# A change to a kernel

A Trainium2 kernel in raw Bass. Each change is traced through the code before it is run; then its result is given, and at the end why.

## The inputs

From the reference program:

~~~python
D_MODEL = 1024
BATCH = 1
SEQ = 512
DEPTH = 1
HEAD_DIM = 64
N_MIX_HEADS = D_MODEL // HEAD_DIM
HEADS_PER_MIXER = N_MIX_HEADS // 4
GROUP_WIDTH = HEADS_PER_MIXER * HEAD_DIM
Q_BLOCK = 128
MOBA_BLOCK = 256
MOBA_TOPK = 3
MLA_Q_RANK = D_MODEL // 4
MLA_KV_RANK = D_MODEL // 8
MLA_NOPE = HEAD_DIM
MLA_ROPE = HEAD_DIM // 2
MLA_V = HEAD_DIM
ROPE_THETA = 10000.0
DILATED_BRANCHES = ((128, 1), (512, 4), (2048, 16))
SWA_WINDOW = 128
SWA_KV_HEADS = 2
SWA_KV_WIDTH = SWA_KV_HEADS * HEAD_DIM
D_FF = 4 * D_MODEL
EPS = 1e-6
NEG = -1e30
COL_WIDTHS = (GROUP_WIDTH, GROUP_WIDTH, GROUP_WIDTH,
              MLA_Q_RANK, MLA_KV_RANK, MLA_ROPE,
              GROUP_WIDTH, GROUP_WIDTH, GROUP_WIDTH,
              GROUP_WIDTH, SWA_KV_WIDTH, SWA_KV_WIDTH)
IN_COLS = sum(COL_WIDTHS)
DEPTH_2 = 2
GRID_W = 64
CTX_LEN = 256
N_MIXERS = 4
NEG_INF = -1e30
F32 = jnp.float32
HY_ORDER = 2
HY_SHORT = 3
HY_EMB = 33
HY_FFN = 64
HY_FAST_DECAY = 0.3
HY_SLOW_DECAY = 1.5
SW_HQ = 16
def setup_inputs(seed=0):
    out = dict(first_inputs(seed))
    for name, value in second_inputs(seed + 1).items():
        if name != "x":
            out[name + "_2"] = value
    return out
def setup_inputs(seed=0):
    import zlib
    import numpy as np
    out = dict(_drawn_inputs(seed))
    spreads = {}
    factors = {'moba_q_g': 8.0,
     'moba_k_g': 8.0,
     'mla_qlat_g': 6.769,
     'mla_kvlat_g': 4.285,
     'mla_q_g': 6.448,
     'mla_k_g': 6.579,
     'dil_q_g': 8.0,
     'dil_k_g': 8.0,
     'swa_q_g': 8.0,
     'swa_k_g': 8.0,
     'swa_sinks': 200.0,
     'group_out_g': 3.55,
     'mlp_norm_g': 3.678,
     'ctx_2': 4.925,
     'ada_b_2': 3.053,
     'norm1_w_2': 8.0,
     'norm2_w_2': 40.684,
     'final_norm_w_2': 24.833,
     'hy_b_in_2': 7.391,
     'hy_short_b_2': 6.934,
     'hy_ffn_b1_2': 3.607,
     'hy_sin_freq_2': 8.0,
     'hy_b_out_2': 64.0,
     'sw_sink_2': 8.0,
     'c_ctx_2': 2.953}
    for name, (base, spread) in spreads.items():
        noise = np.random.default_rng([zlib.crc32(name.encode()), seed]).standard_normal(out[name].shape)
        drawn = base * np.exp(spread * noise) if base else spread * noise
        out[name] = jnp.asarray(drawn.astype(out[name].dtype))
    for name, factor in factors.items():
        out[name] = (out[name] * factor).astype(out[name].dtype)
    return out
~~~

## The kernel

This version passes the check below. Parts that the changes do not touch are left out, as marked.

~~~python
from contextlib import ExitStack
import numpy as np
import concourse.bass as bass
from concourse import mybir
ALU = mybir.AluOpType
ACT = mybir.ActivationFunctionType
F32 = mybir.dt.float32
F32R = mybir.dt.float32r
AX_X = mybir.AxisListType.X
P = 128
D = 1024
KD = D // P
SEQ = 512
CTX = 256
TOK = SEQ + CTX
LT, CT = SEQ // P, CTX // P
# ... lines 17 to 19 left out
HD = 64
IN_COLS = 2464
HEADS = 4
MLA_DIM = 96
N_EXP = 16
CAP_L, CAP_C = 2 * SEQ // N_EXP, 2 * CTX // N_EXP
NS = 3
# ... lines 27 to 34 left out
VEC_ROWS = [
# ... lines 36 to 48 left out
        self.handle = handle
        self.base = 0
    def at(self, n):
        return n + self.base
class Link:
    def __init__(self, eng, signal, start=0):
        self.eng, self.counter, self.start, self.n = eng, signal, start, 0
# ... lines 56 to 62 left out
        self.core, self.name = core, f"{name}{core.stages}"
        self.mem = ExitStack()
        self.used = []
    def sb(self, name, shape, dt=F32):
        return self.mem.enter_context(self.core.nc.sbuf_tensor(f"{self.name}_{name}", shape, dt))
    def ps(self, name, banks=1):
        return self.mem.enter_context(self.core.nc.psum_tensor(f"{self.name}_{name}", [P, banks * 512], F32))
    def counter(self, name, total):
        s = self.core.counter(name)
        self.used.append((s, total))
        return s
# ... lines 74 to 81 left out
class Core:
    def __init__(self, nc, ins, consts, ctx):
        self.nc, self.ins, self.consts, self.ctx = nc, ins, consts, ctx
        self.counters = {}
        self.stages = 0
        sb = lambda n, s: ctx.enter_context(nc.sbuf_tensor(n, s, F32))
# ... lines 88 to 95 left out
        self.freed = self.counter("ring_freed")
        self.chunks = []
        self.issued = 0
        self.reserved = 0
        self.used = 0
    def counter(self, name):
        if name not in self.counters:
            self.counters[name] = Counter(self.ctx.enter_context(self.nc.semaphore(name)))
        return self.counters[name]
    def col(self, name, i=0, n=None):
        at, size = VEC_AT[name]
        return self.vec[:, at + i:at + i + (size - i if n is None else n)]
    def slot(self, n):
        return self.ring[n % NS]
# ... lines 110 to 116 left out
        for dst, src in place(self.slot(n)):
# ... lines 118 to 137 left out
def by_k(slot, width=CW, k=KD):
    return slot[:, 0:k * width].rearrange("p (k n) -> p k n", k=k)
MOD_CHUNKS = 24
def modulation_stage(core):
    nc = core.nc
    n0 = core.used
    Q = 4
    with Stage(core, "mod") as st:
# ... lines 146 to 160 left out
        with st.run() as block:
# ... lines 162 to 187 left out
            def _(pe):
# ... lines 189 to 197 left out
                for r in range(MOD_CHUNKS):
# ... lines 199 to 201 left out
                    for k in range(KD):
                        q = slice(32 * (k % Q), 32 * (k % Q + 1))
                        last = nc.tensor.matmul(pr[r % 2][q, :], c_cols[:, k, :], by_k(core.slot(n0 + r))[:, k, :], start=(k < Q), stop=(k >= KD - Q),
                                                tile_position=(0, 32 * (k % Q)))
# ... lines 206 to 220 left out
def norm_stage(core, name, streams, dst=None):
    nc = core.nc
    x, h = core.x, core.h
    with Stage(core, name) as st:
# ... lines 225 to 230 left out
        odd = st.sb("odd", [P, 2, width])
# ... lines 232 to 287 left out
def product_stage(core, name, widths, tokens, tiles, move, by, take, then=None):
# ... lines 289 to 396 left out
def residual_stage(core, name, gate=None):
# ... lines 398 to 417 left out
def down_stage(core, u):
# ... lines 419 to 424 left out
    with Stage(core, "down") as st:
# ... lines 426 to 435 left out
        def raw(n):
            f, half = n // 2, n % 2
            return by_k(core.slot(n0 + f // 4), D, 4)[:, f % 4, half * CW:(half + 1) * CW]
        with st.run() as block:
# ... lines 440 to 449 left out
            def _(pe):
                for n in range(pieces):
                    f, half = n // 2, n % 2
# ... lines 453 to 462 left out
            def _(act):
                for n in range(pieces):
                    f, half = n // 2, n % 2
# ... lines 466 to 475 left out
            def _(dve):
                for n in range(pieces):
                    f, half = n // 2, n % 2
# ... lines 479 to 482 left out
                    nc.vector.tensor_tensor(w_lo[:, n % B, :], raw(n), w_hi[:, n % B, :], ALU.subtract).then_inc(w_low.handle, 1)
# ... lines 484 to 486 left out
def rms_rows(nc, act, squares, x, scratch, signal):
    nc.scalar.activation(scratch, x, ACT.Square).then_inc(signal.handle, 1)
# ... lines 489 to 501 left out
        at, offs = 0, []
        for _, heads, _ in spans:
# ... lines 504 to 535 left out
def mla_stage(core, cols, q, kf, ukv):
    nc, ins = core.nc, core.ins
    with Stage(core, "mla") as st:
# ... lines 539 to 542 left out
        lat = st.sb("lat", [P, 3, SEQ])
# ... lines 544 to 547 left out
        pl = [st.ps(f"pl{i}") for i in range(3)]
# ... lines 549 to 563 left out
        with st.run() as block:
# ... lines 565 to 573 left out
            def _(pe):
# ... lines 575 to 580 left out
                for t in range(LT):
# ... lines 582 to 587 left out
                    nc.tensor.matmul(pk[t % 2][:], lat[:, 2, t * P:(t + 1) * P], uk[:], start=True, stop=True).then_inc(up_k.handle, 1)
            @block.scalar
            def _(act):
                for t in range(LT):
                    act.wait_ge(up_k.handle, up_k.at(t + 1))
                    nc.scalar.copy(ukv[:, t, :], pk[t % 2][:]).then_inc(k_kept.handle, 1)
# ... lines 594 to 601 left out
            def _(pool):
                for t in range(LT):
                    pool.wait_ge(k_kept.handle, k_kept.at(t + 1))
                    nc.gpsimd.tensor_copy(kf[:, t, :, 0:HD], ukv[:, t, :].rearrange("p (h w) -> p h w", h=HEADS)[:, :, 0:HD]).then_inc(k_built.handle, 1)
                    nc.gpsimd.tensor_copy(kf[:, t, :, HD:MLA_DIM], cols[:, t, B_KR:B_KR + 32].unsqueeze(1).to_broadcast([P, HEADS, 32])).then_inc(k_built.handle, 1)
            @block.vector
            def _(dve):
                link = Link(dve, chain)
                for j, g in enumerate((core.col("mla_qlat_g", 0, 1), core.col("mla_qlat_g", 1, 1), core.col("mla_kvlat_g"))):
                    dve.wait_ge(turned.handle, turned.at(j + 1))
                    nc.vector.tensor_scalar(lat[:, j, :], pl[j][:], g, None, ALU.mult).then_inc(lat_kept.handle, 1)
# ... lines 613 to 622 left out
                for i, v in enumerate((q, kf)):
                    flat = v[:].rearrange("p t h w -> p (t h) w")
# ... lines 625 to 635 left out
def turn_heads_stage(core, name, jobs, zero=(), extra=None):
    nc = core.nc
    with Stage(core, name) as st:
        bank = [st.ps(f"bank{i}", 2) for i in range(4)]
# ... lines 640 to 643 left out
        with st.run() as block:
# ... lines 645 to 662 left out
            def _(act):
                if extra is not None:
                    act.wait_ge(loaded.handle, loaded.at(16 * extra(None, None)))
                for i, (src, tiles, w, dst, gain, scale) in enumerate(jobs):
                    if by[i] == "act":
                        act.wait_ge(turned.handle, turned.at(i + 1))
                        nc.scalar.activation(dst, bank[i % 4][0:w, 0:tiles * P], ACT.Copy, scale=scale if gain is None else gain).then_inc(kept["act"].handle, 1)
# ... lines 670 to 682 left out
def attention_stage(core, name, turns, per, dim, q_tiles, keys, q, k_of, v_of, bias_of, out_of, sink_of=None):
# ... lines 684 to 688 left out
    with Stage(core, name) as st:
# ... lines 690 to 720 left out
        with st.run() as block:
# ... lines 722 to 770 left out
            def _(dve):
                def bias(it, g):
# ... lines 773 to 778 left out
                    for b, (k0, n, bs) in enumerate(pieces[i]):
                        src = ps_s[g % 2][:, b * 512:b * 512 + n]
# ... lines 781 to 808 left out
            def _(act):
# ... lines 810 to 817 left out
                def turn_of_heads(it):
                    exp(it, 0)
                    for g in range(steps):
# ... lines 821 to 825 left out
                        nc.scalar.copy(pt[:, g % 2, 0:n], ps_t[g % nt][:, 0:n]).then_inc(copied.handle, 1)
                run(act, turn_of_heads)
def group_norm_stage(core, o):
    nc = core.nc
    G, W = 4, 256
# ... lines 831 to 834 left out
        bank = [st.ps(f"bank{i}") for i in range(2)]
# ... lines 836 to 875 left out
def turn_tokens_stage(core, name, src, dst, tiles):
    nc = core.nc
    with Stage(core, name) as st:
        bank = [st.ps(f"bank{i}") for i in range(4)]
# ... lines 880 to 882 left out
        with st.run() as block:
# ... lines 884 to 892 left out
            def _(act):
                for i, (t, j) in enumerate(todo):
                    if i % 2 == 0:
                        act.wait_ge(turned.handle, turned.at(i + 1))
                        nc.scalar.copy(dst[:, t, j * 512:(j + 1) * 512], bank[i % 4][:]).then_inc(kept[0].handle, 1)
# ... lines 898 to 903 left out
def first_block(core):
    nc, ins = core.nc, core.ins
    norm_stage(core, "norm_a", [(0, SEQ, core.col("attn_norm_g"), None, None)])
    with Stage(core, "mixers") as mx:
        cols = mx.sb("cols", [P, LT, IN_COLS])
# ... lines 909 to 918 left out
        for g, (name, dim) in enumerate((("moba", HD), ("mla", MLA_DIM), ("dil", HD), ("swa", HD))):
            with Stage(core, f"g_{name}") as gs:
# ... lines 921 to 938 left out
                for hd in range(HEADS):
                    for dst, at, heads, j in ((qT, (A_Q, 0, C_Q, D_Q)[g], HEADS, 0), (kT, (A_K, 0, C_K, D_K)[g], kv, 1)):
                        if hd >= heads:
                            continue
                        if name == "mla":
                            src = lambda t, v=(q96, k96)[j], hd=hd: v[:, t, hd, :]
                            jobs.append((src, LT, dim, dst[0:dim, hd, :], None, float(dim) ** -0.5 if j == 0 else 1.0))
                        else:
                            src = lambda t, c=at + hd * HD: cols[:, t, c:c + HD]
# ... lines 948 to 971 left out
QC = 256
TURNS = D // QC
# ... lines 974 to 982 left out
def hyena_stage(core, gate):
# ... lines 984 to 986 left out
    with Stage(core, "hyena") as st:
# ... lines 988 to 1007 left out
        lat = [st.ps(f"lat{i}") for i in range(2)]
        ctx = [st.ps(f"ctx{i}") for i in range(2)]
# ... lines 1010 to 1032 left out
        gated = st.counter("hy_gated", 2 * TURNS)
# ... lines 1034 to 1040 left out
        def flat(v):
            return v.rearrange("p f n -> p (f n)")
        with st.run() as block:
# ... lines 1044 to 1046 left out
            def _(sp):
                core.used = n0 + 3 * TURNS
                for dst, src in ((net_z, core.consts["filter_z"]), (net_w1[:], ins["hy_ffn_w1_2"]), (net_w2[:], ins["hy_ffn_w2_2"]),
                                 (net_col[:, 0:1], ins["hy_ffn_b1_2"].unsqueeze(1)), (net_col[:, 1:2], ins["hy_ffn_b2_2"].unsqueeze(1)),
                                 (net_col[:, 2:3], ins["hy_sin_freq_2"][0].unsqueeze(1)), (net_col[:, 3:4], ins["hy_sin_freq_2"][1].unsqueeze(1))):
                    sp.dma_start(dst, src).then_inc(net_loaded.handle, 16)
# ... lines 1053 to 1064 left out
            def _(pe):
# ... lines 1066 to 1149 left out
                def turn(it):
# ... lines 1151 to 1154 left out
                    for o in range(2):
                        if o == 0:
                            pe.wait_ge(convolved.handle, it * NP + convolved.at(2))
                        else:
                            pe.wait_ge(gated.handle, it * 2 + gated.at(1))
# ... lines 1160 to 1178 left out
                    pe.wait_ge(gated.handle, it * 2 + gated.at(2))
# ... lines 1180 to 1190 left out
            def await_item(eng, it, what, n):
# ... lines 1192 to 1195 left out
            def _(pool):
# ... lines 1197 to 1200 left out
                pool.sem_inc(core.freed.handle, 1)
                pool.wait_ge(ip_done.handle, ip_done.at(6))
                pool.sem_inc(core.freed.handle, 1)
# ... lines 1204 to 1210 left out
                with pool.Fori(0, TURNS - 1) as it:
                    multiply(it, 0)
                    await_item(pool, it, "proj", 3)
                    pool.sem_inc(core.freed.handle, 1)
                    multiply(it, 1)
                    pool.wait_ge(convolved.handle, it * NP + convolved.at(2 * NP))
                    pool.sem_inc(core.freed.handle, 1)
                    await_item(pool, it, "out", KD - 1)
                    pool.sem_inc(core.freed.handle, 1)
# ... lines 1220 to 1222 left out
                pool.sem_inc(core.freed.handle, 1)
            @block.scalar
            def _(act):
                def keep_even(it, m0, e0):
                    for s in range(6):
                        act.wait_ge(sp_done.handle, it * SP + sp_done.at(m0 + s + 1))
                        act.wait_ge(sp_free.handle, it * SP + sp_free.at(m0 + s - 2 + 1 + 4))
                        nc.scalar.copy(even[:, s % 2, :], spec[(m0 + s) % 4][:, 0:QC]).then_inc(even_kept.handle, 1)
# ... lines 1231 to 1254 left out
                for i in range(NP):
# ... lines 1256 to 1259 left out
                    if i in (1, 3):
                        layer = i // 2
                        act.wait_ge(net_reduced.handle, net_reduced.at(layer + 1))
                        nc.scalar.activation((net_h1, h2[:])[layer], net_arg, ACT.Sin).then_inc(net_bent.handle, 1)
# ... lines 1264 to 1267 left out
            def _(dve):
                def combine(it, link, m0, e0, dst):
                    for a in range(2):
                        for f in range(3):
# ... lines 1272 to 1275 left out
                            odd = spec[m % 4][:, QC:2 * QC]
# ... lines 1277 to 1282 left out
                def make_taps(it, link, o):
                    for t in range(6):
# ... lines 1285 to 1288 left out
                        nc.vector.tensor_tensor(taps[:, 1, t, :], t1[:, 0:QC], t1[:, QC:2 * QC], ALU.subtract).then_inc(taps_made.handle, 1)
                        dve.wait_ge(taps_made.handle, it * 12 + taps_made.at(6 * o + t + 1))
                def products(it, link, o):
# ... lines 1292 to 1308 left out
                    nc.vector.tensor_tensor(flat(pq[:, 1, 1]), lo[1], hi[1], ALU.add).then_inc(combined.handle, 1)
                def gates(it, link, o):
                    for j in range(2):
                        i = await_item(dve, it, "back", 2 * o + j)
                        b = core.vec[:, bass.ds(it * 2 + (VEC_AT["hy_filter_bias_2"][0] + o * KD + j), 1)]
                        y = lambda tile, n: tile[:, 0:n].rearrange("p (a i) -> p a i", a=2)
                        nc.vector.scalar_tensor_tensor(out=y(t1[:], SEQ), in0=parity(u[:, j], 0, SEQ), scalar=b, in1=y(lat[i % 2][:], SEQ), op0=ALU.mult, op1=ALU.add)
                        ins_ = nc.vector.scalar_tensor_tensor(out=y(t2[:], CTX), in0=parity(u[:, j], CTX_AT, CTX), scalar=b, in1=y(ctx[i % 2][:], CTX), op0=ALU.mult, op1=ALU.add)
                        ins_.then_inc(ip_dve.handle, 1)
                        dve.wait_ge(ip_dve.handle, it * ND + ip_dve.at(2 * o + j + 1 + 2))
                        xo = u[:, 2 + 2 * o + j]
                        nc.vector.tensor_tensor(parity(u[:, j], 0, SEQ), y(t1[:], SEQ), parity(xo, 0, SEQ), ALU.mult)
                        last = nc.vector.tensor_tensor(parity(u[:, j], CTX_AT, CTX), y(t2[:], CTX), parity(xo, CTX_AT, CTX), ALU.mult)
                        if j == 0:
                            link(last)
                        else:
                            last.then_inc(gated.handle, 1)
                            dve.wait_ge(gated.handle, it * 2 + gated.at(o + 1))
# ... lines 1327 to 1335 left out
                for layer in range(2):
                    dve.wait_ge(net_done.handle, net_done.at(layer + 1))
# ... lines 1338 to 1346 left out
                    dve.wait_ge(net_bent.handle, net_bent.at(layer + 1))
# ... lines 1348 to 1359 left out
                def turn(it):
# ... lines 1361 to 1368 left out
                    for o in range(2):
# ... lines 1370 to 1375 left out
                        gates(it, link, o)
                    for j in range(KD):
                        i = await_item(dve, it, "out", j)
                        dve.wait_ge(ip_dve.handle, it * ND + ip_dve.at(4 + j + 2))
                        nc.vector.scalar_tensor_tensor(out=x[:, j, 0:SEQ], in0=lat[i % 2][:], scalar=gate[0][:, j:j + 1], in1=x[:, j, 0:SEQ], op0=ALU.mult, op1=ALU.add)
                        nc.vector.scalar_tensor_tensor(out=x[:, j, SEQ:TOK], in0=ctx[i % 2][:, 0:CTX], scalar=gate[1][:, j:j + 1], in1=x[:, j, SEQ:TOK], op0=ALU.mult, op1=ALU.add).then_inc(ip_dve.handle, 1)
# ... lines 1382 to 1384 left out
                turn(TURNS - 1)
                assert links == [LINKS_PER_TURN] * 2, links
# ... lines 1387 to 1393 stand in the diff
    E = N_EXP
# ... lines 1395 to 1408 stand in the diff
        top = st.sb("top", [P, tiles])
        total = st.sb("total", [P, tiles])
# ... lines 1411 to 1421 stand in the diff
        bank = [st.ps(f"bank{i}") for i in range(4)]
        halves = [(t, j) for t in range(tiles) for j in range(2)]
# ... lines 1424 to 1436 left out
        picked = st.counter("route_picked", 1)
        gathers = [(d, c, "l") for d in range(KD) for c in range(2)] + ([(d, 0, "c") for d in range(KD)] if ctx else [])
# ... lines 1439 to 1445 stand in the diff
        chain = st.counter("route_chain", 0)
        spans = [(0, SEQ, CAP_L)] + ([(SEQ, CTX, CAP_C)] if ctx else [])
        n_links = []
        with st.run() as block:
            @block.sync
            def _(sp):
                sp.dma_start(router[:], ins["moe_router_2"][layer].rearrange("(k p) e -> p k e", p=P)).then_inc(loaded.handle, 16)
                sp.dma_start(number[:], core.consts["slot_number"]).then_inc(loaded.handle, 16)
            @block.tensor
            def _(pe):
# ... lines 1456 to 1477 left out
                for t in range(tiles):
                    last = nc.tensor.transpose(pa[:, t * E:(t + 1) * E], pos[:, t * P:(t + 1) * P], core.ident[0:E, 0:E])
                last.then_inc(turned.handle, 1)
                pe.wait_ge(picked.handle, picked.at(1))
                pe.wait_ge(tok_split.handle, tok_split.at(2 * LT))
                pe.wait_ge(tok_kept.handle, tok_kept.at(len(halves)))
                for i, (d, c, s) in enumerate(gathers):
                    if i >= 4:
                        pe.wait_ge(kept[i % 2].handle, kept[i % 2].at((i - 4) // 2 + 1))
                    tt = range(LT) if s == "l" else range(CT)
                    for t in tt:
                        rhs = pick_l[:, t, 8 * c:8 * c + 8, :] if s == "l" else pick_c[:, t]
                        parts = (tok_hi[:, t], tok_lo[:, t]) if s == "l" else (tok_ctx[t],)
                        for n, part in enumerate(parts):
# ... lines 1492 to 1505 stand in the diff
                d, c, s = gathers[i]
                if s == "l":
                    return xe_l[:, 8 * c:8 * c + 8, d, :], bank[i % 4][:].rearrange("p (e s) -> p e s", s=CAP_L)
                return xe_c[:, :, d, :], bank[i % 4][:].rearrange("p (e s) -> p e s", s=CAP_C)
            @block.scalar
            def _(act):
                for i, (t, j) in enumerate(halves):
                    if i == 3:
                        act.wait_ge(shifted.handle, shifted.at(1))
                        nc.scalar.activation(aff[:], aff[:], ACT.Exp).then_inc(raised.handle, 1)
                    act.wait_ge(tok_turned.handle, tok_turned.at(i + 1))
                    dst = tok_hi[:, t] if t < LT else tok_ctx[t - LT]
                    nc.scalar.copy(dst[:, j * 512:(j + 1) * 512], bank[i % 4][:]).then_inc(tok_kept.handle, 1)
                for i in range(0, ng, 2):
# ... lines 1520 to 1525 stand in the diff
                    for i, (t, j) in list(enumerate(halves))[first:last]:
                        dve.wait_ge(tok_kept.handle, tok_kept.at(i + 1))
                        o = slice(j * 512, (j + 1) * 512)
                        nc.vector.tensor_tensor(tok_lo[:, t, o], bank[i % 4][:], tok_hi[:, t, o], ALU.subtract).then_inc(tok_split.handle, 1)
                link = Link(dve, chain)
                dve.wait_ge(scored.handle, scored.at(1))
                nc.vector.tensor_copy(rows, pr[0:E, 0:cols]).then_inc(scores_kept.handle, 1)
                dve.wait_ge(scores_turned.handle, scores_turned.at(1))
                logits = pl[:, 0:tiles * E].rearrange("p (t e) -> p t e", e=E)
                link(nc.vector.tensor_reduce(top[:], logits, AX_X, ALU.max))
                nc.vector.tensor_tensor(aff[:], logits, top[:].unsqueeze(2).to_broadcast([P, tiles, E]), ALU.subtract).then_inc(shifted.handle, 1)
# ... lines 1537 to 1539 left out
                nc.vector.tensor_tensor(aff[:], aff[:], total[:].unsqueeze(2).to_broadcast([P, tiles, E]), ALU.mult).then_inc(softmaxed.handle, 1)
# ... lines 1541 to 1544 left out
                for c0, n, cap in spans:
                    src = rows
                    for _r in range(cap // 8):
                        link(nc.vector.max(best[:], src[:, c0:c0 + n]))
                        link(nc.vector.match_replace(work[:, c0:c0 + n], best[:], src[:, c0:c0 + n], -1.0))
                        src = work
                link(nc.vector.tensor_scalar(sel, work, 0.0, None, ALU.is_lt))
                for c0, n, cap in spans:
                    last = nc.vector.tensor_tensor_scan(pos[:, c0:c0 + n], one[:, 0:n], sel[:, c0:c0 + n], 0.0, ALU.mult, ALU.add)
                link(last)
                nc.vector.tensor_tensor(pos, pos, sel, ALU.mult).then_inc(placed.handle, 1)
                low(3, 2 * LT)
# ... lines 1557 to 1580 stand in the diff
                    nc.vector.tensor_copy(dst, bank[i % 4][:, 0:SEQ if s == "l" else CTX]).then_inc(spread_kept.handle, 1)
                n_links.append(link.n)
        st.used = [(s, n) if s is not chain else (chain, n_links[0]) for s, n in st.used]
GU_CHUNKS, DOWN_CHUNKS = 4, 2
FF_E = 1024
FH, FQ = 512, 256
EXPERT_ORDER = []
for _e in range(N_EXP):
    EXPERT_ORDER += [("gu", _e, _i) for _i in range(GU_CHUNKS)]
    if _e:
        EXPERT_ORDER += [("down", _e - 1, _i) for _i in range(DOWN_CHUNKS)]
EXPERT_ORDER += [("down", N_EXP - 1, _i) for _i in range(DOWN_CHUNKS)]
# ... lines 1593 to 1597 left out
def scatter_plan(ctx, spare, more):
    plan, ready = [], []
    last = len(EXPERT_ORDER) - 1
    owner = {}
    def bank(banks):
        b = min(banks, key=lambda b: owner.get(b, -1))
        owner[b] = len(plan)
        return b
    for n, (what, e, i) in enumerate(EXPERT_ORDER):
# ... lines 1607 to 1609 left out
        if what == "down" and i == DOWN_CHUNKS - 1:
            if e % 2 == 1:
                ready += [(2, ("l", e // 2, d)) for d in range(KD)]
            if ctx and e % 4 == 3:
                ready += [(2, ("c", e // 4, d)) for d in range(KD)]
# ... lines 1615 to 1621 stand in the diff
    E = N_EXP
    at = {item: n for n, item in enumerate(EXPERT_ORDER)}
    streams = ("l", "c") if ctx else ("l",)
    with Stage(core, "experts") as st:
        act_l = st.sb("act_l", [P, FH])
        hid_l = st.sb("hid_l", [P, FH])
        turn_l = st.sb("turn_l", [P, 4, 2, CAP_L])
        if ctx:
            act_c = st.sb("act_c", [P, FQ])
# ... lines 1631 to 1637 stand in the diff
            banks, spare, more = [st.ps("psc"), pg_l, pu_l, pg_c, pu_c], [0], [1, 2, 3, 4]
        else:
            banks, spare, more = [st.ps(f"psc{i}") for i in range(3)] + [pg_l, pu_l], [0, 1, 2], [3, 4]
        plan = scatter_plan(ctx, spare, more)
        place = {item[1:4]: m for m, item in enumerate(plan)}
        silu_done = {s: st.counter(f"ex_silu_done_{s}", E) for s in streams}
        hid_made = {s: st.counter(f"ex_hid_made_{s}", E) for s in streams}
# ... lines 1645 to 1650 stand in the diff
            eng.wait_ge(core.freed.handle, n0 + at[item] + 1)
        def scattered_of(s, group):
            return scattered.at(place[s, group, KD - 1] + 1)
        with st.run() as block:
            @block.sync
            def _(sp):
                core.reserved = 0
                core.used = n0 + len(EXPERT_ORDER)
                core.stream(sp, core.used)
            @block.tensor
# ... lines 1661 to 1689 stand in the diff
                        pe.wait_ge(turn_kept[streams[-1]].handle, turn_kept[streams[-1]].at(e))
                    for c in range(4):
                        last = nc.tensor.transpose(pt[:, c * P:(c + 1) * P], hid_l[:, c * P:(c + 1) * P], core.ident[:])
                    last.then_inc(turned["l"].handle, 1)
                def turn_ctx(e):
                    pe.wait_ge(hid_made["c"].handle, hid_made["c"].at(e + 1))
                    pe.wait_ge(turn_kept["l"].handle, turn_kept["l"].at(e + 1))
                    for c in range(2):
                        last = nc.tensor.transpose(pt[:, c * P:(c + 1) * P], hid_c[:, c * P:(c + 1) * P], core.ident[:])
                    last.then_inc(turned["c"].handle, 1)
# ... lines 1700 to 1710 stand in the diff
                m = 0
                for n, (what, e, i) in enumerate(EXPERT_ORDER):
                    core.await_chunk(pe, n0 + n)
                    if what == "gu":
                        if i == 0 and e:
                            for s in streams:
                                pe.wait_ge(hid_made[s].handle, hid_made[s].at(e))
# ... lines 1718 to 1722 left out
                    else:
                        if i == 0:
                            if e == E - 1:
                                turn_lat(e)
                                if ctx:
                                    turn_ctx(e)
                            for s in streams:
# ... lines 1730 to 1735 stand in the diff
                        m += 1
            @block.scalar
            def _(act):
                def silu(e):
                    await_used(act, ("gu", e, GU_CHUNKS - 1))
                    if e:
                        act.wait_ge(hid_made["l"].handle, hid_made["l"].at(e))
                    nc.scalar.activation(act_l[:], pg_l[:], ACT.Silu).then_inc(silu_done["l"].handle, 1)
                    if ctx:
                        if e:
                            act.wait_ge(hid_made["c"].handle, hid_made["c"].at(e))
                        nc.scalar.activation(act_c[:], pg_c[:, 0:FQ], ACT.Silu).then_inc(silu_done["c"].handle, 1)
                def keep_turned(e):
                    act.wait_ge(turned["l"].handle, turned["l"].at(e + 1))
                    nc.scalar.copy(turn_l[:].rearrange("p c h s -> p (c h s)"), pt[:]).then_inc(turn_kept["l"].handle, 1)
                    if ctx:
                        act.wait_ge(turned["c"].handle, turned["c"].at(e + 1))
# ... lines 1753 to 1763 stand in the diff
                        rows = slice((e % 4) * CAP_C, (e % 4 + 1) * CAP_C)
                        for q in range(4):
                            last = nc.scalar.copy(y_c[rows, e // 4 % 2, FQ * q:FQ * (q + 1)], py_c[CAP_C * q:CAP_C * (q + 1), 0:FQ])
                        last.then_inc(y_kept["c"].handle, 1)
                for e in range(E):
# ... lines 1769 to 1772 left out
                keep_y(E - 1)
            @block.vector
            def _(dve):
                def product(e):
                    for s in streams:
                        a, u, v = (act_l[:], pu_l[:], hid_l[:]) if s == "l" else (act_c[:], pu_c[:, 0:FQ], hid_c[:])
# ... lines 1779 to 1785 stand in the diff
                        dve.wait_ge(added.handle, added.at(m - KD + 1))
                    c0, n, j = (0, SEQ, 0) if s == "l" else (SEQ, CTX, 1)
                    nc.vector.scalar_tensor_tensor(out=x[:, d, c0:c0 + n], in0=banks[bank][:, 0:n], scalar=gate[j][:, d:d + 1], in1=x[:, d, c0:c0 + n],
                                                   op0=ALU.mult, op1=ALU.add).then_inc(added.handle, 1)
                m = 0
# ... lines 1791 to 1808 stand in the diff
    with Stage(core, "axial") as st:
        rope = st.sb("rope", [P, 2, LT, 32])
# ... lines 1811 to 1841 left out
def attention_layer(core, gate):
    nc, ins = core.nc, core.ins
    KV, REP, W = 4, 4, 1536
    with Stage(core, "swa2") as st:
        cols = st.sb("cols", [P, LT + CT, W])
        lat, both = list(range(LT)), list(range(LT + CT))
# ... lines 1848 to 1885 left out
def second_block(core, out, debug):
    def mod(layer, i, s):
        at = layer * 48 + i * KD
        return core.mod[:, at:at + KD, s]
    def streams(layer, gain, i, both):
        g = lambda: core.col(gain, layer * KD, KD)
        lat = [(0, SEQ, g(), mod(layer, i + 1, 0), mod(layer, i, 0))]
# ... lines 1893 to 1909 left out
        core = Core(nc, ins, consts, ctx)
# ... lines 1911 to 1924 left out
def constants():
# ... lines 1926 to 1946 left out
    for name, L in (("l", SEQ), ("c", CTX)):
# ... lines 1948 to 1954 left out
        both = np.stack([window, window], axis=1)
        both[0, 1, :] = 0.0
        win_all.append(both[order].reshape(-1, P, 2, D).transpose(1, 0, 2, 3))
        half = L // 2
        freq = np.arange(half) + 0.5
        pos = [np.arange(0, L, 2), np.arange(1, L, 2)]
# ... lines 1961 to 1998 left out
def pack_vectors(inputs):
    cols = [np.asarray(inputs[name], np.float32).reshape(-1, P) for rows in VEC_ROWS for name, _ in rows]
    packed = np.zeros((P, 3 * P), np.float32)
    for (name, _), part in zip((row for rows in VEC_ROWS for row in rows), cols):
        at, n = VEC_AT[name]
        packed[:, at:at + n] = part.T
    return packed
def pack(inputs):
    flat = lambda parts: np.concatenate([np.ascontiguousarray(p).reshape(-1) for p in parts])
# ... lines 2008 to 2045 left out
~~~

## The check

Each version is built for the chip and then run in the instruction-level simulator with its race detector on. The run must end, and the outputs must be finite and agree with the reference within bounds. A version can fail by a data race, a semaphore race, a deadlock, NaN or inf, wrong values, a read of memory that it has not written, or a refusal by the build. The simulator fills memory that was never written with NaN and refuses most reads of bytes that still belong to an earlier tile. The race detector takes semaphore waits and drains, with what follows from them, as order. Queue order serves between TensorE's matmuls and transposes, except in the row-tile case below; on another engine it does not order a compute instruction's write after an earlier compute instruction's read, whatever the distance. It also counts as data races, when nothing orders them, two engines on one PSUM bank and 32-partition quadrant, reads included; two matmuls from different row tiles of one tiling mode into one bank and quadrant; and two Pool instructions in which different Q7 cores both read or both write the same 16 partitions, the cores being counted from each operand's start partition. A wait on an engine's compute instruction covers its earlier compute instructions. Most reads of SBUF or PSUM bytes last written under another tensor's name are refused, padding included.

## Change 1, to the kernel above

~~~diff
--- before.py
+++ after.py
@@ -1387,7 +1387,7 @@
                 links[:] = [n_pre + TURNS * LINKS_PER_TURN]
         st.used = [(s, n) if s is not chain else (chain, links[0]) for s, n in st.used]
 LINKS_PER_TURN = 2 * (6 + 4 + 2 + 1) + 12
-def route_stage(core, layer, ctx, xe_l, xe_c, sp_l, sp_c):
+def route_stage(core, layer, ctx, xe_l, xe_c, sp_l, sp_c, gate_rows):
     nc, ins = core.nc, core.ins
     tiles = LT + (CT if ctx else 0)
     cols = tiles * P
@@ -1395,14 +1395,15 @@
     with Stage(core, "route") as st:
         tok_hi = st.sb("tok_hi", [P, LT, D], F32R)
         tok_lo = st.sb("tok_lo", [P, LT, D], F32R)
-        flat = sp_l[:].rearrange("p j n -> p (j n)")
+        with nc.sbuf_tensor(f"{st.name}_scratch", [E, 3 * cols + SEQ], F32) as scratch:
+            rows, work, pos = (scratch[:, i * cols:(i + 1) * cols] for i in range(3))
+            one = scratch[:, 3 * cols:3 * cols + SEQ]
+        pick_l = st.sb("pick_l", [P, LT, E, CAP_L], F32R)
+        assert core.reserved == (1 if ctx else 0)
         if ctx:
-            rows, work, pos = (flat[0:E, i * cols:(i + 1) * cols] for i in range(3))
-            one = flat[0:E, 3 * cols:3 * cols + SEQ]
-            tok_ctx = [flat[:, 3 * cols + SEQ:3 * cols + SEQ + D], sp_c[:].rearrange("p j n -> p (j n)")]
-        else:
-            rows, work, pos = (st.sb(n, [E, cols])[:] for n in ("rows", "work", "pos"))
-            one = st.sb("one", [E, SEQ])[:]
+            lent = core.slot(core.used + NS - 1)
+            tok_ctx = [lent[:, i * D:(i + 1) * D] for i in range(CT)]
+            pick_c = lent[:, CT * D:CT * D + CT * E * CAP_C].rearrange("p (t e s) -> p t e s", t=CT, e=E)
         router = st.sb("router", [P, KD, E])
         number = st.sb("number", [P, CAP_L])
         aff = st.sb("aff", [P, tiles, E])
@@ -1411,11 +1412,6 @@
         best = st.sb("best", [E, 8])
         sel = rows
         at = st.sb("at", [P, tiles, E])
-        pick_l = st.sb("pick_l", [P, LT, E, CAP_L], F32R)
-        assert core.reserved == (1 if ctx else 0)
-        gated_l = (core.slot(core.used + NS - 1)[:] if ctx else core.h[:].rearrange("p k n -> p (k n)")[:, 0:LT * E * CAP_L]).rearrange(
-            "p (t e s) -> p t e s", t=LT, e=E)
-        pick_c = st.sb("pick_c", [P, CT, E, CAP_C]) if ctx else None
         pl = st.ps("logits")
         pr = st.ps("by_expert", 2)
         pa = st.ps("places")
@@ -1439,7 +1435,9 @@
         ng = len(gathers)
         gathered = st.counter("route_gathered", ng)
         kept = [st.counter("route_kept_act", ng // 2), st.counter("route_kept_dve", ng // 2)]
-        gated = st.counter("route_gated", 2 if ctx else 1)
+        gated = st.counter("route_gated", 1) if ctx else None
+        gates_found = st.counter("route_gates_found", 1)
+        gates_kept = st.counter("route_gates_kept", 4)
         scatters = [("l", j) for j in range(E // 2)] + ([("c", j) for j in range(E // 4)] if ctx else [])
         spread = st.counter("route_spread", len(scatters))
         spread_kept = st.counter("route_spread_kept", len(scatters))
@@ -1492,14 +1490,20 @@
                             last = nc.tensor.matmul(bank[i % 4][:], part[:, d * P:(d + 1) * P], rhs.rearrange("p e s -> p (e s)"),
                                                     start=(t == 0 and n == 0), stop=(t == tt[-1] and n == len(parts) - 1))
                     last.then_inc(gathered.handle, 1)
-                pe.wait_ge(gated.handle, gated.at(2 if ctx else 1))
+                for j in range(E // 2):
+                    for t in range(LT):
+                        last = nc.tensor.matmul(pl[:, 2 * j:2 * j + 2], pick_l[:, t, 2 * j:2 * j + 2, :].rearrange("p e s -> p (e s)").bitcast(F32), aff[:, t, 2 * j:2 * j + 2],
+                                                start=(t == 0), stop=(t == LT - 1))
+                last.then_inc(gates_found.handle, 1)
+                if ctx:
+                    pe.wait_ge(gated.handle, gated.at(1))
                 for i in (0, 1):
                     pe.wait_ge(kept[i].handle, kept[i].at(ng // 2))
                 for i, (s, j) in enumerate(scatters):
                     if i >= 4:
                         pe.wait_ge(spread_kept.handle, spread_kept.at(i - 3))
                     for t in range(LT if s == "l" else CT):
-                        src = gated_l[:, t, 2 * j:2 * j + 2, :] if s == "l" else pick_c[:, t, 4 * j:4 * j + 4, :]
+                        src = pick_l[:, t, 2 * j:2 * j + 2, :].bitcast(F32) if s == "l" else pick_c[:, t, 4 * j:4 * j + 4, :]
                         last = nc.tensor.transpose(bank[i % 4][:, t * P:(t + 1) * P], src.rearrange("p e s -> p (e s)"), core.ident[:])
                     last.then_inc(spread.handle, 1)
             def keep(i):
@@ -1520,6 +1524,11 @@
                     act.wait_ge(gathered.handle, gathered.at(i + 1))
                     dst, src = keep(i)
                     nc.scalar.copy(dst, src).then_inc(kept[0].handle, 1)
+                act.wait_ge(gates_found.handle, gates_found.at(1))
+                for odd in range(2):
+                    for half in range(2):
+                        nc.scalar.copy(gate_rows[64 * half:64 * half + 64, :].rearrange("p (j o) -> p o j", o=2)[:, odd, :],
+                                       pl[64 * odd:64 * odd + 64, 0:E].rearrange("p (j o) -> p o j", o=2)[:, odd, :]).then_inc(gates_kept.handle, 1)
             @block.vector
             def _(dve):
                 def low(first, last):
@@ -1557,24 +1566,20 @@
                 dve.wait_ge(turned.handle, turned.at(1))
                 link(nc.vector.tensor_copy(at[:], pa[:, 0:tiles * E].rearrange("p (t e) -> p t e", e=E)))
                 dve.wait_ge(loaded.handle, loaded.at(32))
-                sets = [(pick_l[:, t], gated_l[:, t], t, CAP_L) for t in range(LT)] + ([(pick_c[:, t], pick_c[:, t], LT + t, CAP_C) for t in range(CT)] if ctx else [])
-                for v, _, t, cap in sets:
+                sets = [(pick_l[:, t], t, CAP_L) for t in range(LT)] + ([(pick_c[:, t], LT + t, CAP_C) for t in range(CT)] if ctx else [])
+                for v, t, cap in sets:
                     last = nc.vector.tensor_tensor(v, number[:, 0:cap].unsqueeze(1).to_broadcast([P, E, cap]),
                                                    at[:, t, :].unsqueeze(2).to_broadcast([P, E, cap]), ALU.is_equal)
                 last.then_inc(picked.handle, 1)
-                dve.wait_ge(picked.handle, picked.at(1))
-                def gates(some):
-                    for v, g, t, cap in some:
-                        last = nc.vector.tensor_tensor(g, v, aff[:, t, :].unsqueeze(2).to_broadcast([P, E, cap]), ALU.mult)
-                    last.then_inc(gated.handle, 1)
-                gates(sets[:LT])
                 for i in range(1, ng, 2):
                     dve.wait_ge(gathered.handle, gathered.at(i + 1))
                     dst, src = keep(i)
                     nc.vector.tensor_copy(dst, src).then_inc(kept[1].handle, 1)
                 if ctx:
                     dve.wait_ge(gathered.handle, gathered.at(ng))
-                    gates(sets[LT:])
+                    for v, t, cap in sets[LT:]:
+                        last = nc.vector.tensor_tensor(v, v, aff[:, t, :].unsqueeze(2).to_broadcast([P, E, cap]), ALU.mult)
+                    last.then_inc(gated.handle, 1)
                 for i, (s, j) in enumerate(scatters):
                     dve.wait_ge(spread.handle, spread.at(i + 1))
                     dst = sp_l[:, j, :] if s == "l" else sp_c[:, j, :]
@@ -1615,7 +1620,7 @@
     for _, item in ready:
         plan.append((last, *item, bank(spare + more)))
     return plan
-def experts_stage(core, layer, ctx, xe_l, xe_c, sp_l, sp_c, gate):
+def experts_stage(core, layer, ctx, xe_l, xe_c, sp_l, sp_c, gate_rows, gate):
     nc = core.nc
     n0 = core.used
     x = core.x
@@ -1631,7 +1636,9 @@
             hid_c = st.sb("hid_c", [P, FQ])
             turn_c = st.sb("turn_c", [P, 2, 4, CAP_C])
             y_c = st.sb("y_c", [P, 2, D])
-        y_l = core.h[:].rearrange("p k n -> p (k n)")[:, N_EXP * KD * CAP_C:].rearrange("p (j d) -> p j d", j=2)
+        y_whole = st.sb("y_whole", [P, FH], F32R)
+        y_high = st.sb("y_high", [P, 2, D], F32R)
+        y_low = st.sb("y_low", [P, 2, D], F32R)
         pg_l, pu_l, py_l, pt = st.ps("pg_l"), st.ps("pu_l"), st.ps("py_l"), st.ps("pt")
         if ctx:
             pg_c, pu_c, py_c = st.ps("pg_c"), st.ps("pu_c"), st.ps("py_c")
@@ -1645,6 +1652,8 @@
         turned = {s: st.counter(f"ex_turned_{s}", E) for s in streams}
         turn_kept = {s: st.counter(f"ex_turn_kept_{s}", E) for s in streams}
         y_kept = {s: st.counter(f"ex_y_kept_{s}", E) for s in streams}
+        y_seen = st.counter("ex_y_seen", E)
+        y_rested = st.counter("ex_y_rested", E)
         scattered = st.counter("ex_scattered", len(plan))
         added = st.counter("ex_added", len(plan))
         def await_used(eng, item):
@@ -1661,29 +1670,47 @@
             def _(pe):
                 def gate_up(e, i):
                     w = core.slot(n0 + at["gu", e, i])[:].rearrange("p (k m n) -> p k m n", k=2, m=2)
-                    for kk in range(2):
-                        k = 2 * i + kk
-                        for m in range(2):
+                    some = [(kk, m) for kk in range(2) for m in range(2)]
+                    def lat():
+                        for kk, m in some:
+                            k = 2 * i + kk
                             for half in range(2):
                                 last = nc.tensor.matmul((pg_l, pu_l)[m][64 * half:64 * half + 64, :], xe_l[:, e, k, :], w[:, kk, m, FH * half:FH * (half + 1)],
                                                         start=(k == 0), stop=(k == KD - 1), tile_position=(0, 64 * half))
-                            if ctx:
-                                for q in range(4):
-                                    last = nc.tensor.matmul((pg_c, pu_c)[m][32 * q:32 * q + 32, 0:FQ], xe_c[:, e, k, :], w[:, kk, m, FQ * q:FQ * (q + 1)],
-                                                            start=(k == 0), stop=(k == KD - 1), tile_position=(0, 32 * q))
-                    last.then_inc(core.freed.handle, 1)
+                        return last
+                    def context():
+                        for kk, m in some:
+                            k = 2 * i + kk
+                            for q in range(4):
+                                last = nc.tensor.matmul((pg_c, pu_c)[m][32 * q:32 * q + 32, 0:FQ], xe_c[:, e, k, :], w[:, kk, m, FQ * q:FQ * (q + 1)],
+                                                        start=(k == 0), stop=(k == KD - 1), tile_position=(0, 32 * q))
+                        return last
+                    in_turn(i, lat, context).then_inc(core.freed.handle, 1)
                 def down(e, i):
                     w = by_k(core.slot(n0 + at["down", e, i]), D, 4)
-                    for c in range(4):
-                        f = 4 * i + c
-                        for half in range(2):
-                            last = nc.tensor.matmul(py_l[64 * half:64 * half + 64, :], turn_l[:, c, i, :], w[:, c, FH * half:FH * (half + 1)],
-                                                    start=(f == 0), stop=(f == KD - 1), tile_position=(0, 64 * half))
-                        if ctx:
+                    def lat():
+                        for c in range(4):
+                            f = 4 * i + c
+                            for half in range(2):
+                                last = nc.tensor.matmul(py_l[64 * half:64 * half + 64, :], turn_l[:, c, i, :], w[:, c, FH * half:FH * (half + 1)],
+                                                        start=(f == 0), stop=(f == KD - 1), tile_position=(0, 64 * half))
+                        return last
+                    def context():
+                        for c in range(4):
+                            f = 4 * i + c
                             for q in range(4):
                                 last = nc.tensor.matmul(py_c[32 * q:32 * q + 32, 0:FQ], turn_c[:, f % 2, f // 2, :], w[:, c, FQ * q:FQ * (q + 1)],
                                                         start=(f == 0), stop=(f == KD - 1), tile_position=(0, 32 * q))
-                    last.then_inc(core.freed.handle, 1)
+                        return last
+                    in_turn(i, lat, context).then_inc(core.freed.handle, 1)
+                def in_turn(i, lat, context):
+                    if not ctx:
+                        return lat()
+                    if i % 2:
+                        context()
+                        return lat()
+                    lat()
+                    return context()
                 def turn_lat(e):
                     pe.wait_ge(hid_made["l"].handle, hid_made["l"].at(e + 1))
                     if e:
@@ -1700,11 +1727,15 @@
                 def scatter(m, s, group, d, bank):
                     if d == 0:
                         pe.wait_ge(y_kept[s].handle, y_kept[s].at((2 if s == "l" else 4) * (group + 1)))
+                        if s == "l":
+                            pe.wait_ge(y_rested.handle, y_rested.at(2 * (group + 1)))
                     before = [j for j in range(m) if plan[j][4] == bank]
                     if before:
                         pe.wait_ge(added.handle, added.at(before[-1] + 1))
                     if s == "l":
-                        last = nc.tensor.matmul(banks[bank][:], y_l[:, group % 2, d * P:(d + 1) * P], sp_l[:, group, :], start=True, stop=True)
+                        for part in (y_high, y_low):
+                            last = nc.tensor.matmul(banks[bank][:], part[:, group % 2, d * P:(d + 1) * P], sp_l[:, group, :].bitcast(F32R),
+                                                    start=(part is y_high), stop=(part is y_low))
                     else:
                         last = nc.tensor.matmul(banks[bank][:, 0:CTX], y_c[:, group % 2, d * P:(d + 1) * P], sp_c[:, group, :], start=True, stop=True)
                     last.then_inc(scattered.handle, 1)
@@ -1730,6 +1761,8 @@
                                 pe.wait_ge(turn_kept[s].handle, turn_kept[s].at(e + 1))
                                 if e:
                                     pe.wait_ge(y_kept[s].handle, y_kept[s].at(e))
+                            if e:
+                                pe.wait_ge(y_rested.handle, y_rested.at(e))
                         down(e, i)
                     while m < len(plan) and plan[m][0] == n:
                         scatter(m, *plan[m][1:])
@@ -1753,11 +1786,14 @@
                         nc.scalar.copy(turn_c[:].rearrange("p c q s -> p (c q s)"), pt[:, 0:FQ]).then_inc(turn_kept["c"].handle, 1)
                 def keep_y(e):
                     await_used(act, ("down", e, DOWN_CHUNKS - 1))
+                    if e:
+                        act.wait_ge(y_rested.handle, y_rested.at(e))
+                    nc.scalar.copy(y_whole[:], py_l[:]).then_inc(y_seen.handle, 1)
                     if e >= 4:
                         act.wait_ge(scattered.handle, scattered_of("l", e // 2 - 2))
                     rows = slice((e % 2) * CAP_L, (e % 2 + 1) * CAP_L)
-                    nc.scalar.copy(y_l[rows, e // 2 % 2, 0:FH], py_l[0:CAP_L, :])
-                    nc.scalar.copy(y_l[rows, e // 2 % 2, FH:D], py_l[CAP_L:P, :]).then_inc(y_kept["l"].handle, 1)
+                    nc.scalar.copy(y_high[rows, e // 2 % 2, 0:FH], py_l[0:CAP_L, :])
+                    nc.scalar.copy(y_high[rows, e // 2 % 2, FH:D], py_l[CAP_L:P, :]).then_inc(y_kept["l"].handle, 1)
                     if ctx:
                         if e >= 8:
                             act.wait_ge(scattered.handle, scattered_of("c", e // 4 - 2))
@@ -1779,7 +1815,19 @@
                         dve.wait_ge(silu_done[s].handle, silu_done[s].at(e + 1))
                         if e:
                             dve.wait_ge(turned[s].handle, turned[s].at(e))
-                        nc.vector.tensor_tensor(v, a, u, ALU.mult).then_inc(hid_made[s].handle, 1)
+                        if s == "l":
+                            nc.vector.scalar_tensor_tensor(out=v, in0=a, scalar=gate_rows[:, e:e + 1], in1=u, op0=ALU.mult, op1=ALU.mult).then_inc(hid_made[s].handle, 1)
+                        else:
+                            nc.vector.tensor_tensor(v, a, u, ALU.mult).then_inc(hid_made[s].handle, 1)
+                def rest_of_y(e):
+                    dve.wait_ge(y_seen.handle, y_seen.at(e + 1))
+                    if e >= 4:
+                        dve.wait_ge(scattered.handle, scattered_of("l", e // 2 - 2))
+                    rows = slice((e % 2) * CAP_L, (e % 2 + 1) * CAP_L)
+                    for half in range(2):
+                        part = slice(64 * half, 64 * half + 64)
+                        last = nc.vector.tensor_tensor(y_low[rows, e // 2 % 2, FH * half:FH * (half + 1)], py_l[part, :], y_whole[part, :], ALU.subtract)
+                    last.then_inc(y_rested.handle, 1)
                 def add(m, s, group, d, bank):
                     dve.wait_ge(scattered.handle, scattered.at(m + 1))
                     if m >= KD:
@@ -1791,18 +1839,21 @@
                 for n, (what, e, i) in enumerate(EXPERT_ORDER):
                     if what == "gu" and i == GU_CHUNKS - 1:
                         product(e)
+                    if what == "down" and i == DOWN_CHUNKS - 1:
+                        rest_of_y(e)
                     while m < len(plan) and plan[m][0] == n:
                         add(m, *plan[m][1:])
                         m += 1
 def moe(core, layer, ctx, gate):
     with Stage(core, "moe") as st:
         xe_l = st.sb("xe_l", [P, N_EXP, KD, CAP_L])
-        sp_l = st.sb("sp_l", [P, N_EXP // 2, SEQ])
+        sp_l = st.sb("sp_l", [P, N_EXP // 2, SEQ], F32R)
+        gate_rows = st.sb("gate_rows", [P, N_EXP])
         sp_c = st.sb("sp_c", [P, N_EXP // 4, CTX]) if ctx else None
         spare = core.h[:].rearrange("p k n -> p (k n)")[:, 0:N_EXP * KD * CAP_C]
         xe_c = spare.rearrange("p (e k s) -> p e k s", e=N_EXP, k=KD) if ctx else None
-        route_stage(core, layer, ctx, xe_l, xe_c, sp_l, sp_c)
-        experts_stage(core, layer, ctx, xe_l, xe_c, sp_l, sp_c, gate)
+        route_stage(core, layer, ctx, xe_l, xe_c, sp_l, sp_c, gate_rows)
+        experts_stage(core, layer, ctx, xe_l, xe_c, sp_l, sp_c, gate_rows, gate)
 def axial_rope_stage(core, cols):
     nc = core.nc
     H = 20
~~~

### Trace

1. The hunks, in order.
- `route_stage` gains `gate_rows`.
- `rows`, `work`, `pos`, `one` move to a `scratch` tensor closed at once; `pick_l` is allocated next; `tok_ctx` and `pick_c` move to the ring slot `lent`.
- `gated_l` and the allocated `pick_c` are removed.
- `gated` total becomes 1; `gates_found` (1) and `gates_kept` (4) are new.
- PE: gate matmuls into `pl[:, 2j:2j+2]`; the spread transposes read `pick_l` as F32.
- ACT: four copies from `pl` to `gate_rows`.
- DVE: the latent gating and `wait_ge(picked)` are removed; context gating stays in place.
- `experts_stage` gains `gate_rows`; `y_whole`, `y_high`, `y_low` replace `y_l`; counters `y_seen`, `y_rested`.
- `gate_up` and `down` are reordered by `in_turn`.
- `scatter` uses two F32R matmuls and waits on `y_rested`; `down` waits on `y_rested`.
- `keep_y` copies `py_l` to `y_whole`, then to `y_high`.
- `product` applies the gate; `rest_of_y` reads `py_l` on DVE.
- `moe`: `sp_l` becomes F32R, `gate_rows` is allocated.

2. `scratch` under `pick_l`. With ctx, cols = 768 and scratch is 3·768 + 512 = 2816 floats = 11264 B; without ctx, 2048 floats = 8192 B. `pick_l` is 4·16·64·4 = 16384 B, so if it takes the released address it covers scratch whole and `router` lies beyond it. Is scratch still in use when `pick_l` is written? The last PE read is the transpose of `pos`, ending in `last.then_inc(turned.handle, 1)`, and DVE does `dve.wait_ge(turned.handle, turned.at(1))` before `is_equal`. DVE's last scratch access increments `placed`; the PE wait on `placed` is in lines left out. All four `pick_l[:, t]` are written under that name before `picked`, and no printed line touches scratch afterwards.

3. The lent slot. `by_k` in `down` views a slot as 4 × 1024 = 4096 floats. `tok_ctx` takes 0..2048 and `pick_c` takes 2048..2048 + 2·16·32 = 3072, disjoint and in range. The assert checks that `core.reserved` is 1, and that reservation holds the slot back from the stream; the stage-entry ordering is in lines left out. ACT writes `tok_ctx` before `tok_kept.at(len(halves))`, which PE awaits.

4. Gate matmuls. The stationary operand is [128 tokens, 2·64], the moving one `aff[:, t, 2j:2j+2]`, the output [128, 2]. For j = 0, columns 0:2 accumulate over t = 0..3; j = 1 starts on columns 2:4 and clears the bank's bits. The Trainium skill, "PSUM — Partial Sum Buffer", states that a first matmul clears bits and not data, so the finished group 0 keeps its sum; j = 7 ends at column 16. DVE's reads of `logits` and its write of `aff` precede the instruction that increments `picked`, and PE waits on `picked.at(1)`, which covers them.

5. Copies to `gate_rows`. Output partition is 64·(expert parity) + slot, column is the expert. For odd = 0 the source is `pl[0:64]`, columns 0, 2, .., 14; for odd = 1 it is `pl[64:128]`, columns 1, 3, .., 15. Both halves of `gate_rows` get each, so all 128 × 16 elements are written, matching `hid_l` rows 64·half + slot. ACT waits on `gates_found.at(1)`; PE then writes only `bank[..]`. Four increments equal the total 4. Scaling the hidden row before the linear down projection equals scaling the pick matrix.

6. The removed `wait_ge(picked)`. The in-place multiply reads `pick_c`, written by DVE itself. It stands behind `gathered.at(ng)`, and PE reached those gathers through `picked.at(1)`, so the chain orders it.

7. `in_turn`. The start flags depend on k or f only, the latent and context matmuls use separate banks, and `freed` rides on whichever matmul is issued last in the chunk. One increment per chunk remains.

8. `keep_y` against `rest_of_y`, expert 0. ACT waits for chunk ("down", 0, 1), then:
`nc.scalar.copy(y_whole[:], py_l[:]).then_inc(y_seen.handle, 1)` makes `y_seen` 1;
`nc.scalar.copy(y_high[rows, .., 0:FH], py_l[0:CAP_L, :])` reads quadrants 0 and 1;
`nc.scalar.copy(y_high[rows, .., FH:D], py_l[CAP_L:P, :])` reads quadrants 2 and 3 and increments `y_kept["l"]`.
DVE does `dve.wait_ge(y_seen.handle, y_seen.at(e + 1))` and then reads `py_l[0:64]` and `py_l[64:128]`. `py_l` is one bank. Does anything place DVE's reads before or after the two `y_high` copies? The `y_seen` wait covers the first copy and earlier ACT work, not the later two. `rest_of_y` has no wait on `y_kept`. ACT's wait `y_rested.at(e)` concerns expert e − 1, and is skipped at e = 0. For e ≥ 4 both engines wait on the same `scattered_of("l", e // 2 - 2)`, a PE event that does not order them against each other.

9. Could an earlier DVE wait cover the copies? DVE runs `product(e + 1)` before `rest_of_y(e)`, waiting on `silu_done.at(e + 2)`. Whether `silu(e + 1)` follows `keep_y(e)` on ACT is in lines left out. The last trip needs no such line: `keep_y(E - 1)` stands after the loop, behind `silu(15)`. Before `rest_of_y(15)` DVE has waited on `silu_done.at(16)`, on `y_seen.at(16)`, and on scatters. A scatter that follows `y_kept.at(16)` is latent group 7, which itself waits on `y_rested.at(16)`, or context group 3, whose `add` comes after `rest_of_y(15)` in DVE's loop. So at e = 15 at the latest ACT and DVE read the same bank and quadrants unordered. The Trainium skill, "PSUM — Partial Sum Buffer", states that a ScalarE read with a VectorE read on one bank and quadrant collides, and the check counts such reads as a data race.

10. Other new orderings. `y_whole` is rewritten only after `y_rested.at(e)`. `down(e, 0)` overwrites `py_l` after `y_kept.at(e)` and `y_rested.at(e)`. Group 0's scatter waits on 2 and 2, group 7's on 16 and 16, equal to the totals E. `y_low[rows, e // 2 % 2]` is rewritten behind `scattered_of`. Rows 0:64 and 64:128 of each buffer are written by experts 2g and 2g + 1 before the scatter reads them.

11. A cycle of waits? `rest_of_y(0)` needs `y_seen` 1, which needs chunk ("down", 0, 1), which needs nothing later on DVE than `product(0)`. `keep_y(1)` needs `y_rested` 1, produced behind `product(1)` and `silu(1)`. For e = 4, group 0 becomes ready at ("down", 1, 1), 18 chunks earlier; the placement lines of `scatter_plan` are left out. The printed lines form no cycle.

12. Operands and space. `rest_of_y` has one PSUM input and one SBUF input, both from the same start partition, and an SBUF output. `product` has one PSUM tensor input, with `a` and the scalar both at partition 0. The experts stage grows by 2048 + 8192 + 8192 B plus 64 B for `gate_rows`; the total cannot be formed from the printed lines. On mixing F32R and F32 views of one tensor the Trainium skill does not say.

13. Weighing. A build refusal over space or the released `scratch` would come first, but no printed line establishes it. The routing stage closes in steps 2 to 6. The unordered ACT and DVE reads of `py_l` follow from printed lines on every schedule, probably at expert 0 of the first MoE layer and at expert 15 at the latest. The forecast is a data race, a PSUM bank conflict on `py_l`.

Verdict before the run: it fails with a data race (chance of passing: 4 in 100).

### Result

The version failed with a data race.

~~~text
PsumBankConflict: PSUM bank conflict (core 0): DVE READ(experts30_py_l) and the earlier Activation READ(experts30_py_l) both use PSUM bank 2, partitions 0-31, and nothing orders them: the earlier instruction is Activation instruction #764 and engine DVE is only synchronized with Activation instructions through #763.
Prior Instruction I-13721 : ACT TensorCopy out=[dt.float32r@experts30_y_high_set:[[2048, 64], [1, 512]]] in=[dt.float32@experts30_py_l_set:[[512, 64], [1, 512]]] 
Current Instruction I-14025 : DVE TensorTensor wait:S[ex_y_seen]>=1 out=[dt.float32r@experts30_y_low_set:[[2048, 64], [1, 512]]] in=[dt.float32@experts30_py_l_set:[[512, 64], [1, 512]], dt.float32r@experts30_y_whole_set:[[512, 64], [1, 512]]] op=AluOpType.subtract 
~~~

## Trying a fix

Steps 8 and 9 found this: Activation #764 is the first `y_high` copy; DVE I-14025, waiting `ex_y_seen` at least 1, is synchronized only through #763, the `y_whole` copy. Both read bank 2. `rest_of_y` must wait for `y_kept["l"]`, whose increment follows all three copies.

~~~diff
--- before.py
+++ after.py
@@ -1821,5 +1821,5 @@
                             nc.vector.tensor_tensor(v, a, u, ALU.mult).then_inc(hid_made[s].handle, 1)
                 def rest_of_y(e):
-                    dve.wait_ge(y_seen.handle, y_seen.at(e + 1))
+                    dve.wait_ge(y_kept["l"].handle, y_kept["l"].at(e + 1))
                     if e >= 4:
                         dve.wait_ge(scattered.handle, scattered_of("l", e // 2 - 2))
~~~

The increment of `y_kept["l"]` rides on ACT's last read of `py_l`, so the wait covers the `y_whole` write too. ACT's next read of `py_l` stands behind `y_rested`, which closes the other direction. The scatter wait before the copies is one that DVE already had, so no new cycle appears. `y_seen` stays without a waiter, as `gates_kept` does in the printed lines. A fault hidden in the later layer or in the values is the remaining risk. Chance of passing: 86 in 100.

The patched version passed the check.

The run confirms that the reads of `py_l` are now ordered, and the build and the values pass with them; the patched version was not run on a chip. The patch cures the fault and keeps the split into high and low parts. DVE's subtraction no longer runs beside ACT's `y_high` copies; where the two read the same quadrants, that overlap was the fault itself. Moving the `y_whole` copy below those copies, so that `y_seen` covers them, would be another place, untried.

## Why change 1 failed

The deciding rule comes from the race detector's check and from the Trainium skill, "PSUM — Partial Sum Buffer": two engines on one bank and quadrant collide, reads against reads included. Before the change ACT alone read `py_l`, and PE's next writes to it waited on `y_kept`. A chip could be harmed too (not run): that page reports `PSUM_COLLISION`, status 1004, and mostly wrong read data when such reads overlap.

The trace in hindsight. Step 8 decided it, and step 9 supplied the rule. Step 9 left expert 0 open because the order of `silu` and `keep_y` is in left-out lines; the wait `ex_y_seen>=1` in the message settles that expert 0 fails. The build accepted the space, the released `scratch` and the F32R views, doubted in steps 12 and 13, and the patched version keeps them. Steps 2, 3 and 11 rested on left-out lines, and step 2 on a guess about the released address.

To carry over. When a change has a second engine read or write a PSUM bank, check for each 32-partition quadrant that both engines touch that waits order every pair of their accesses, one way or the other, reads included. A wait on a compute instruction's increment covers that instruction and that engine's earlier compute instructions, not its later ones.
